# A change to a kernel

A Trainium2 kernel in raw Bass. Each change is traced through the code before it is run; then its result is given, and at the end why.

## The inputs

From the reference program:

~~~python
D_MODEL = 1024
BATCH = 1
SEQ = 256
DEPTH = 2
CHUNK = 64
N_BRANCH = 4
W_BRANCH = 512
LRU_HEADS = 8
LRU_BLOCK = W_BRANCH // LRU_HEADS
LRU_CONV = 4
LRU_C = 8.0
SWA_HEADS = 8
SWA_KV_HEADS = 2
SWA_HEAD_DIM = W_BRANCH // SWA_HEADS
SWA_WINDOW = 128
SWA_PREV_CHUNKS = SWA_WINDOW // CHUNK - 1
ROPE_THETA = 10000.0
MLSTM_HEADS = 4
MLSTM_HEAD_DIM = W_BRANCH // MLSTM_HEADS
CONV_WIDTH = 31
D_FF = 2816
FFN_RESIDUAL = 0.5
PLE_DIM = 256
N_NORMS = 4
LN_EPS = 1e-5
DEEPNORM_ALPHA = (2 * DEPTH) ** 0.25
DEEPNORM_BETA = (8 * DEPTH) ** -0.25
MASK_VALUE = -1e30
_COLS = (W_BRANCH, W_BRANCH,
         SWA_HEADS * SWA_HEAD_DIM, SWA_KV_HEADS * SWA_HEAD_DIM, SWA_KV_HEADS * SWA_HEAD_DIM,
         W_BRANCH, W_BRANCH, W_BRANCH, W_BRANCH, MLSTM_HEADS, MLSTM_HEADS,
         W_BRANCH, W_BRANCH,
         N_BRANCH * D_MODEL)
SPLIT_POINTS = tuple(int(c) for c in np.cumsum(_COLS)[:-1])
N_IN = int(sum(_COLS))
MLSTM_F_COL = SPLIT_POINTS[9]
~~~

The reference program's inputs, by name, type and shape:

~~~text
x: float32 [1, 256, 1024]
p: float32 [2, 1, 256, 256]
ln_g: float32 [2, 4, 1024]
ln_b: float32 [2, 4, 1024]
ffn_w_in: float32 [2, 2, 1024, 5632]
ffn_w_out: float32 [2, 2, 2816, 1024]
w_in: float32 [2, 1024, 8968]
b_in: float32 [2, 8968]
conv_w: float32 [2, 4, 512]
conv_b: float32 [2, 512]
w_rg: float32 [2, 2, 8, 64, 64]
b_rg: float32 [2, 2, 512]
lru_lambda: float32 [2, 512]
sinks: float32 [2, 8]
dw_w: float32 [2, 31, 512]
dw_b: float32 [2, 512]
cln_g: float32 [2, 512]
cln_b: float32 [2, 512]
w_br: float32 [2, 4, 512, 1024]
w_out: float32 [2, 1024, 1024]
ple_w: float32 [2, 256, 1024]
ple_gate_w: float32 [2, 1024, 1024]
ple_gate_b: float32 [2, 1024]
~~~

## The kernel

This version passes the check below. Parts that the changes do not touch are left out, as marked.

~~~python
from contextlib import ExitStack
import numpy as np
import concourse.bass as bass
from concourse import mybir
F32 = mybir.dt.float32
F32R = mybir.dt.float32r
ALU = mybir.AluOpType
ACT = mybir.ActivationFunctionType
AX_X = mybir.AxisListType.X
P = 128
DEPTH = 2
T = 256
TT = T // P
D = 1024
KD = D // P
DFF = 2816
NFF = DFF // 256
W = 512
KW = W // P
NB = 4
L = 64
NCH = T // L
PAD = L
TAPS = 31
LTAPS = 4
HEADS_C = 4
ALPHA = float((2 * DEPTH) ** 0.25)
# ... lines 28 to 51 left out
PC_DB, PC_CG, PC_CLB = 104, 108, 112
ROWS0 = 116
PC_DW = 116
PC_G = PC_DW + TAPS * KW
PC_B = PC_G + 32
PCN = PC_B + 32
# ... lines 58 to 79 left out
def build(nc, x, p, ln_g, ln_b, ffn_w_in, ffn_w_out, w_in, b_in, conv_w, conv_b, w_rg, b_rg,
# ... lines 81 to 83 left out
    with ctx:
        def sb(name, shape, dt=F32):
            return ctx.enter_context(nc.sbuf_tensor(name, shape, dt))
        def sem(name):
            return ctx.enter_context(nc.semaphore(name))
# ... lines 89 to 91 left out
        xtok = sb("xtok", [P, TT, D])
        big = sb("big", [P, 2176])
        r = big[:, 0:TT * D].rearrange("p (t d) -> p t d", t=TT)
        g_bc = sb("g_bc", [P, D])
        b_bc = sb("b_bc", [P, D])
        wide = sb("wide", [P, 2080])
        xT = wide[:, 0:KD * T].rearrange("p (k t) -> p k t", k=KD)
        xhi = sb("xhi", [P, KD, PAD + T], F32R)
        xlo = sb("xlo", [P, KD, PAD + T], F32R)
# ... lines 101 to 104 left out
        S = sb("S", [P, 8, 1024])
        kc = sb("kc", [P, K_N])
        pc = sb("pc", [P, DEPTH, PCN])
# ... lines 108 to 110 left out
        cvb = sb("cvb", [P, W])
# ... lines 112 to 116 left out
        rstd = sb("rstd", [P, TT])
        stats = sb("stats", [P, TT, 2, 6])
        mv = sb("mv", [P, TT, 2])
        lam4 = sb("lam4", [P, DEPTH, KW])
# ... lines 121 to 129 left out
        axp = wide[:, 0:KW * (T + LTAPS - 1)].rearrange("p (m t) -> p m t", m=KW)
        vext = wide[:, 1040:1040 + 1032].rearrange("p (s h e) -> p s h e", s=2, h=4)
        merged = xT
# ... lines 133 to 135 left out
        E1 = b_bc[:, 0:512].rearrange("p (h t) -> p h t", h=4)
# ... lines 137 to 140 left out
        kr = S[:, 3, 0:2 * (PAD + T)].rearrange("p (m t) -> p m t", m=2)
# ... lines 142 to 147 left out
        ps = ctx.enter_context(nc.psum_tensor("ps", [P, 8, 512], F32))
# ... lines 149 to 187 left out
        gb_in = sem("gb_in")
        gelu_made = sem("gelu_made")
        glu_made = sem("glu_made")
        h_made = sem("h_made")
        hc_T = sem("hc_T")
        hc_made = sem("hc_made")
        hhi_made = sem("hhi_made")
# ... lines 195 to 201 stand in the diff
        lay_in = sem("lay_in")
        mean_done = sem("mean_done")
        mhi_made = sem("mhi_made")
        mlo_made = sem("mlo_made")
        num_done = sem("num_done")
        om_made = sem("om_made")
        om_sqrt = sem("om_sqrt")
# ... lines 209 to 231 left out
        rows_in = [sem(f"rows_in{l}") for l in range(DEPTH)]
# ... lines 233 to 240 left out
        u_made = sem("u_made")
        var_made = sem("var_made")
        vec_step = sem("vec_step")
        vw_made = sem("vw_made")
        whi_made = sem("whi_made")
        wlo_made = sem("wlo_made")
# ... lines 247 to 253 stand in the diff
        z_made = sem("z_made")
        zs_made = sem("zs_made")
        phi = bhi[:, 0, 0:2, :]
        plo = blo[:, 0, 0:2, :]
        block = ctx.enter_context(nc.Block())
        @block.sync
        def _(sp):
            def chunk(c, src, shape, j=0):
                slot = c % RING
                if not (isinstance(j, int) and c < RING):
                    sp.wait_ge(wlo_made, RING * j + (c - RING + 1))
# ... lines 265 to 270 left out
                for u in range(2):
                    a = (slice(None), slice(None), u) if len(shape) == 3 else \
                        (slice(None), slice(u * shape[0] // 2, (u + 1) * shape[0] // 2))
                    sp.dma_start(dst[a], src[a]).then_inc(raw_full[slot], 16)
            def tiles(w, k0, kn, c0, cn):
                return w.rearrange("(k p) n -> p k n", p=P)[:, k0:k0 + kn, c0:c0 + cn]
            def ffn(c0, l, f):
# ... lines 278 to 286 left out
                with sp.Fori(1, NFF - 1) as j:
# ... lines 288 to 291 left out
            for t in range(TT):
                sp.dma_start(xtok[:, t, :], x[0, P * t:P * t + P, :]).then_inc(x_in, 16)
            sp.dma_start(kc[:, K_ID:K_ID + P], consts[:, K_ID:K_ID + P]).then_inc(ident_in, 16)
            for l in range(DEPTH):
                base = l * CHUNKS
                ffn(base + AT_FFN1, l, 0)
                for g, off in enumerate(GROUPS):
                    for kk in range(2):
# ... lines 300 to 302 left out
                        else:
                            chunk(c, tiles(w_in[l], 4 * kk, 4, off, W), (4, W))
                c = base + AT_STEP
                for n in ORDER:
                    for hf_ in range(2):
                        for kk in range(2):
                            chunk(c, tiles(w_in[l], 4 * kk, 4, GATES + n * D + hf_ * W, W), (4, W))
                            c += 1
                        chunk(c, tiles(w_br[l, n], 0, 4, hf_ * W, W), (4, W))
                        c += 1
                for kk in range(2):
                    for cg in range(2):
                        chunk(c, tiles(w_out[l], 4 * kk, 4, cg * W, W), (4, W))
                        c += 1
                ffn(base + AT_FFN2, l, 1)
                chunk(base + AT_PW, tiles(ple_w[l], 0, 2, 0, D), (2, D))
                c = base + AT_PG
                for kk in range(2):
# ... lines 321 to 330 stand in the diff
        def _(pool):
            step = [0]
            def link(ins):
                step[0] += 1
                ins.then_inc(pool_step, 1)
                pool.wait_ge(pool_step, step[0])
            def load_gb(l, i):
                for dst, src in ((g_bc, ln_g), (b_bc, ln_b)):
                    pool.dma_start(dst[:, :], src[l, i:i + 1, :].to_broadcast([P, D])).then_inc(gb_in, 16)
            def load_layer(l):
# ... lines 341 to 348 left out
                pool.dma_start(cvb[:, :], b_in[l:l + 1, C_V:C_V + W].to_broadcast([P, W])).then_inc(lay_in, 16)
                pool.dma_start(bvb[:, :], b_in[l:l + 1, B_V:B_V + P].to_broadcast([P, P])).then_inc(lay_in, 16)
                pool.dma_start(snk[:, :], sinks[l:l + 1, :].to_broadcast([P, 8])).then_inc(lay_in, 16)
            def convolution(l):
# ... lines 353 to 355 left out
                for k in range(TAPS):
                    if k == 0:
                        for m in range(n):
                            ins = nc.gpsimd.tensor_scalar(yc[:, m, :], gl[:, m, 0:T], pc[:, l, PC_DW + m:PC_DW + m + 1],
                                                          pc[:, l, PC_DB + m:PC_DB + m + 1], ALU.mult, ALU.add)
                    else:
                        prod = g_bc[:, 0:n * T].rearrange("p (m t) -> p m t", m=n)
                        for m in range(n):
                            w = PC_DW + KW * k + m
                            ins = nc.gpsimd.tensor_scalar(prod[:, m, :], gl[:, m, k:k + T], pc[:, l, w:w + 1], 0.0,
                                                          ALU.mult, ALU.add)
                        link(ins)
                        ins = nc.gpsimd.tensor_tensor(yc[:, 0:n, :], yc[:, 0:n, :], prod, ALU.add)
# ... lines 369 to 371 left out
            nc.gpsimd.memset(xhi[:, :, 0:PAD].bitcast(F32), 0.0)
            nc.gpsimd.memset(xlo[:, :, 0:PAD].bitcast(F32), 0.0)
            nc.gpsimd.memset(half[:, :], -0.5)
            nc.gpsimd.memset(ones_d[:, :], 1.0 / W)
            link(nc.gpsimd.memset(wbd[:, :, :], 0.0))
            for l in range(DEPTH):
# ... lines 378 to 399 left out
            for l in range(DEPTH):
                for i in range(4):
                    nn = 4 * l + i
                    for t in range(TT):
                        pool.wait_ge(var_made, 2 * nn + t + 1)
                        link(nc.gpsimd.tensor_scalar(rstd[:, t:t + 1], mv[:, t, 1:2], EPS, None, ALU.add))
                        nc.gpsimd.tensor_tensor(rstd[:, t:t + 1], rstd[:, t:t + 1], half[:, 0:1],
                                                ALU.pow).then_inc(rstd_made, 1)
                    if i == 1:
# ... lines 409 to 424 stand in the diff
                        load_gb((nn + 1) // 4, (nn + 1) % 4)
                    if i == 1:
                        if l + 1 < DEPTH:
                            load_layer(l + 1)
        @block.scalar
        def _(act):
            made = [0]
            step = [0]
            def link(ins):
                step[0] += 1
                ins.then_inc(act_step, 1)
                act.wait_ge(act_step, step[0])
            def hi(c, j=0, kv=False):
# ... lines 438 to 441 left out
                if kv:
                    src = raw[:, slot, 0:1024].rearrange("p (k n) -> p k n", k=4)
                    dst = whi[:, slot, 0:1536].rearrange("p (k n) -> p k n", k=4)
                    for h in range(2):
                        for u in range(2):
                            nc.scalar.copy(dst[:, :, 128 * h + 64 * u:128 * h + 64 * u + 64],
                                           src[:, :, 64 * h:64 * h + 64])
                    nc.scalar.copy(dst[:, :, 256:384], src[:, :, 128:256]).then_inc(whi_made, 1)
                else:
                    nc.scalar.copy(whi[:, slot, :], raw[:, slot, :]).then_inc(whi_made, 1)
            def his(upto, kv=()):
                while made[0] < min(upto, DEPTH * CHUNKS):
                    hi(made[0], kv=made[0] in kv)
                    made[0] += 1
            def ffn(c0, n0, middle=None):
                def group(n, c, par, j=0):
# ... lines 458 to 462 left out
                    nc.scalar.copy(hhi[:, par, :, :], hf[:, :, :]).then_inc(hhi_made, 1)
# ... lines 464 to 466 left out
                if middle is not None:
                    middle()
                with act.Fori(0, (NFF - 1) // 2) as j:
                    for u in range(2):
                        hi(c + 3 * u, 2 * j)
                        hi(c + 3 * u + 1, 2 * j)
# ... lines 473 to 491 stand in the diff
                                               func, bias=pc[:, l, col + m:col + m + 1])
                ins.then_inc(signal, 1)
            def flat(bank, n):
                return ps[:, bank:bank + n, :].rearrange("p a b -> p (a b)")
            his(1)
            split_x(0)
            for l in range(DEPTH):
                base = l * CHUNKS
                kv = (base + AT_STEP - 2, base + AT_STEP - 1)
                ffn(base + AT_FFN1, 2 * l * NFF)
# ... lines 502 to 508 stand in the diff
                def group(g):
                    his(base + AT_IN + 2 * g + 4, kv)
                    act.wait_ge(chunk_used, base + AT_IN + 2 * g + 2)
                    his(base + AT_IN + 2 * g + 5, kv)
                group(0)
                evac(l, sg, ACT.Sigmoid, bias_col(D_G), 0, sgd_made)
# ... lines 515 to 517 left out
                evac(l, axp[:, :, LTAPS - 1:], ACT.Identity, bias_col(A_X), 0, ax_made)
                act.wait_ge(f_abs, l + 1)
                nc.scalar.activation(S[0:4, 7, 768:1024], S[0:4, 7, 512:768], ACT.Exp, scale=-1.0).then_inc(f_exp, 1)
# ... lines 521 to 524 left out
                evac(l, s4(6), ACT.Identity, bias_col(C_Q), 0, cq_made)
# ... lines 526 to 530 left out
                for m in range(KW):
                    nc.scalar.activation(s4(5)[:, m, :], s4(3)[:, m, :], ACT.Exp, scale=lam4[:, l, m:m + 1])
                for m in range(KW):
                    ins = nc.scalar.activation(s4(0)[:, m, :], s4(3)[:, m, :], ACT.Tanh, scale=lam4[:, l, m:m + 1])
                ins.then_inc(a_made, 1)
                group(5)
                evac(l, s4(7), ACT.Identity, bias_col(C_K), 2, ck_made)
                act.wait_ge(om_made, l + 1)
                nc.scalar.activation(S[:, 0, :], S[:, 3, :], ACT.Sqrt, scale=-1.0).then_inc(om_sqrt, 1)
                act.wait_ge(e_arg, l + 1)
                nc.scalar.activation(S[:, 1, :], S[:, 1, :], ACT.Exp, scale=-1.0)
                nc.scalar.activation(b_bc[:, 0:512], b_bc[:, 0:512], ACT.Exp, scale=-1.0).then_inc(e_made, 1)
                nc.scalar.activation(emm[:, :, :], acol[:, 2:4, :], ACT.Exp, scale=-1.0).then_inc(emm_made, 1)
                group(6)
                act.wait_ge(bA_made, l + 1)
                nc.scalar.copy(bhi[:, 0, :, :], s4(5)).then_inc(bhi_made, 1)
# ... lines 547 to 550 left out
                evac(l, qraw, ACT.Identity, bias_col(B_Q), 0, bq_made)
                group(9)
                evac(l, qraw[:, 4:6, :], ACT.Identity, PC_K2, 2, bk_made, tiles=2)
                for s in range(8):
                    n = ORDER[s // 2]
                    if s == 4:
                        act.wait_ge(chunk_used, base + AT_STEP + 3 * s)
                        act.wait_ge(bD_made, l + 1)
                        nc.scalar.copy(bhi[:, 1, :, :], s4(1)).then_inc(bhi_made, 1)
                    his(base + AT_STEP + 3 * s + 4)
                    if s == 0:
                        act.wait_ge(bC_made, l + 1)
                        nc.scalar.copy(bhi[:, 1, :, :], s4(3)).then_inc(bhi_made, 1)
# ... lines 564 to 567 left out
                    evac(l, sg, ACT.Sigmoid, bias_col(GATES + n * D + (s % 2) * W), 0, sig_made)
                    if s == 1:
                        act.wait_ge(s_done, l + 1)
                        for pr in range(2):
                            ins = nc.scalar.activation(S[:, 6 + pr, :], flat(4 + 2 * pr, 2), ACT.Identity, scale=0.125)
# ... lines 573 to 579 left out
                    if s == 3:
# ... lines 581 to 583 left out
                        for m in range(KW):
                            ins = nc.scalar.activation(s4(1)[:, m, :], yc[:, m, :], ACT.Silu,
                                                       scale=pc[:, l, PC_CG + m:PC_CG + m + 1],
                                                       bias=pc[:, l, PC_CLB + m:PC_CLB + m + 1])
                        ins.then_inc(bD_made, 1)
                    if s == 4:
                        act.wait_ge(p_T, l + 1)
                        for pr in range(2):
                            ins = nc.scalar.copy(S[:, 4 + pr, :], flat(4 + 2 * pr, 2))
                        ins.then_inc(pt_made, 1)
                    if s == 5:
                        act.wait_ge(bB_made, l + 1)
                        nc.scalar.copy(bhi[:, 0, :, :], s4(2)).then_inc(bhi_made, 1)
                for h in range(2):
                    act.wait_ge(prod_made, 8 * l + 7 + h)
# ... lines 599 to 611 stand in the diff
                    z = S[:, 5 + t, W * c:W * c + W]
                    nc.scalar.activation(z, z, ACT.Sigmoid).then_inc(zs_made, 1)
                    if a == 0:
                        his(base + CHUNKS + 1)
                    if a == 2:
# ... lines 617 to 623 stand in the diff
            step = [0]
            def link(ins):
                step[0] += 1
                ins.then_inc(vec_step, 1)
                dve.wait_ge(vec_step, step[0])
            def lo(c, j=0, kv=False):
                slot = c % RING
                dve.wait_ge(whi_made, c + 1 + RING * j)
                if kv:
# ... lines 633 to 635 left out
                    for a, b, w in [(0, 0, 64), (64, 0, 64), (128, 64, 64), (192, 64, 64), (256, 128, 128)]:
                        ins = nc.vector.tensor_tensor(dst[:, :, a:a + w], src[:, :, b:b + w],
                                                      high[:, :, a:a + w].bitcast(F32), ALU.subtract)
                    ins.then_inc(wlo_made, 1)
                else:
                    nc.vector.tensor_tensor(wlo[:, slot, :], raw[:, slot, :], whi[:, slot, :].bitcast(F32),
                                            ALU.subtract).then_inc(wlo_made, 1)
            def los(upto, kv=()):
                while made[0] < min(upto, DEPTH * CHUNKS):
                    lo(made[0], kv=made[0] in kv)
                    made[0] += 1
            def ffn(c0, n0, middle=None):
                def group(n, par):
# ... lines 649 to 655 left out
                    nc.vector.tensor_tensor(hlo[:, par, :, :], hf[:, :, :], hhi[:, par, :, :].bitcast(F32),
                                            ALU.subtract).then_inc(hlo_made, 1)
                los(c0 + 4)
                c = made[0]
                group(n0, 0)
                if middle is not None:
                    middle()
                with dve.Fori(0, (NFF - 1) // 2) as j:
                    for u in range(2):
                        lo(c + 3 * u, 2 * j)
                        lo(c + 3 * u + 1, 2 * j)
# ... lines 667 to 689 stand in the diff
                nn = 4 * l + i
# ... lines 691 to 703 stand in the diff
                    if c == 1:
                        link(ins)
                        nc.vector.bn_aggr(mv[:, t, :], stats[:, t, :, :].rearrange("p a b -> p (a b)")).then_inc(var_made, 1)
                    if a == 2:
                        normalise(0)
# ... lines 709 to 715 stand in the diff
            def ffn_quarters(n, last_chunk):
                def make(a, t, c):
                    if a < 3:
                        dve.wait_ge(down_done, 3 * n + a + 1)
                    else:
                        dve.wait_ge(chunk_used, last_chunk + 1)
                    residual(t, c, ps[:, 4 + 2 * t + c, :])
                return [(t, c, lambda a=a, t=t, c=c: make(a, t, c)) for a, (t, c) in enumerate(BY_TOKENS)]
            def log1p(t, s, e, q, pl, between=None):
                link(nc.vector.tensor_scalar(s, e, 2.0, None, ALU.add))
# ... lines 726 to 729 left out
                if between is not None:
                    between()
                for k in (13, 11, 9, 7, 5, 3):
                    link(nc.vector.scalar_tensor_tensor(pl, pl, 1.0 / k, q, ALU.add, ALU.mult))
                link(nc.vector.scalar_tensor_tensor(t, pl, 1.0, s, ALU.add, ALU.mult))
            def conv_taps(l, k0, k1):
                m = KW - 1
                for k in range(k0, k1):
                    w = pc[:, l, PC_DW + KW * k + m:PC_DW + KW * k + m + 1]
                    src = gl[:, m, k:k + T]
                    if k == 0:
                        ins = nc.vector.tensor_scalar(yc[:, m, :], src, w, pc[:, l, PC_DB + m:PC_DB + m + 1],
                                                      ALU.mult, ALU.add)
                    else:
                        ins = nc.vector.scalar_tensor_tensor(yc[:, m, :], src, w, yc[:, m, :], ALU.mult, ALU.add)
# ... lines 745 to 748 left out
            def branch_low(slot, src, count):
                dve.wait_ge(bhi_made, count)
                nc.vector.tensor_tensor(blo[:, slot, :, :], src, bhi[:, slot, :, :].bitcast(F32),
                                        ALU.subtract).then_inc(blo_made, 1)
            def merged_low(l, h):
                dve.wait_ge(mhi_made, 2 * l + h + 1)
                nc.vector.tensor_tensor(xlo[:, 4 * h:4 * h + 4, PAD:PAD + T], merged[:, 4 * h:4 * h + 4, :],
                                        xhi[:, 4 * h:4 * h + 4, PAD:PAD + T].bitcast(F32),
                                        ALU.subtract).then_inc(mlo_made, 1)
                los(l * CHUNKS + AT_OUT + 2 + h)
            def parameters():
                for l in range(DEPTH):
                    dve.wait_ge(prow_T, l + 1)
                    nc.vector.tensor_copy(pc[:, l, 0:ROWS0], ps[:, 2 + l, 0:ROWS0])
                    nc.vector.tensor_copy(pc[:, l, ROWS0:PC_G], ps[:, 2 + l, P:P + TAPS * KW])
                    nc.vector.tensor_copy(pc[:, l, PC_G:PCN], ps[:, 2 + l, 2 * P:2 * P + 64]).then_inc(pc_made, 1)
            def decay_arguments():
                dve.wait_ge(pc_made, DEPTH)
                for l in range(DEPTH):
                    lam = pc[:, l, PC_LAM:PC_LAM + 4]
# ... lines 769 to 771 left out
                    if l + 1 < DEPTH:
                        link(ins)
                    else:
                        ins.then_inc(lam_abs, 1)
            def recurrence_rates():
                dve.wait_ge(lam_exp, 1)
                log1p(spt[:, 4, :], spt[:, 2, :], spt[:, 1, :], spt[:, 3, :], spt[:, 4, :])
                link(nc.vector.tensor_scalar(spt[:, 4, :], spt[:, 4, :], 2.0, None, ALU.mult))
                link(nc.vector.tensor_tensor(spt[:, 4, :], spt[:, 4, :], spt[:, 5, :], ALU.add))
# ... lines 781 to 787 stand in the diff
                ffn(base + AT_FFN1, 2 * l * NFF)
                los(base + AT_IN + 1)
                if l == 0:
                    parameters()
                norm(l, 0, ffn_quarters(2 * l, base + AT_IN - 1), base + AT_IN + 2)
                if l == 0:
                    decay_arguments()
                def group(g):
                    los(base + AT_IN + 2 * g + 4, kv)
                    dve.wait_ge(chunk_used, base + AT_IN + 2 * g + 2)
# ... lines 798 to 804 stand in the diff
                if l == 0:
                    recurrence_rates()
                los(base + AT_IN + 4, kv)
                rw = [S[0:4, 7, 256 * k:256 * k + 256] for k in range(4)]
                rt = [S[0:4, 6, 256 * k:256 * k + 256] for k in range(4)]
                group(1)
                dve.wait_ge(sgd_made, l + 1)
                for m in range(KW):
                    ins = nc.vector.scalar_tensor_tensor(
                        gl[:, m, TAPS - 1:], ps[:, 2 + m // 2, 256 * (m % 2):256 * (m % 2) + 256],
                        pc[:, l, bias_col(D_A) + m:bias_col(D_A) + m + 1], sg[:, m, :], ALU.add, ALU.mult)
# ... lines 816 to 820 left out
                nc.vector.tensor_scalar(rw[0], ps[0:4, 7, 0:256], bif[:, 0:1], None, ALU.add)
                link(nc.vector.tensor_scalar(rw[1], ps[0:4, 7, 256:512], bif[:, 1:2], None, ALU.add))
# ... lines 823 to 828 left out
                link(nc.vector.scalar_tensor_tensor(rw[1], rt[3], -2.0, rw[1], ALU.mult, ALU.add))
                link(nc.vector.tensor_tensor_scan(rt[0], kc[0:4, K_ONE:K_ONE + T], rw[1], 0.0, ALU.mult, ALU.add))
                link(nc.vector.tensor_tensor(rows[:, 0, :], rw[0], rt[0], ALU.subtract))
                link(nc.vector.tensor_tensor_scan(rows[:, 1, :], rows[:, 0, :], rows[:, 0, :], 0.0, ALU.max, ALU.max))
                nc.vector.tensor_tensor(rows[:, 2, :], rows[:, 1, :], rt[0], ALU.add).then_inc(rows_made, 1)
                group(3)
                dve.wait_ge(ax_made, l + 1)
                for k in range(LTAPS):
                    for m in range(KW):
                        u = s4(1)[:, m, :]
                        w = pc[:, l, PC_CW + KW * k + m:PC_CW + KW * k + m + 1]
                        if k == 0:
                            ins = nc.vector.tensor_scalar(u, axp[:, m, 0:T], w, pc[:, l, PC_CB + m:PC_CB + m + 1],
                                                          ALU.mult, ALU.add)
                        else:
                            ins = nc.vector.scalar_tensor_tensor(u, axp[:, m, k:k + T], w, u, ALU.mult, ALU.add)
# ... lines 845 to 854 left out
                nc.vector.scalar_tensor_tensor(S[:, 3, :], S[:, 3, :], 1.0, S[:, 0, :], ALU.add,
# ... lines 856 to 858 left out
                for h in range(4):
                    mt = ps[:, 5 + h // 2, 256 * (h % 2):256 * (h % 2) + 256]
                    nc.vector.tensor_scalar(E0[:, h, :], mt, acol[:, 0, h:h + 1], 0.0, ALU.subtract, ALU.max)
                    ins = nc.vector.tensor_scalar(E1[:, h, :], mt[:, P:T], acol[:, 1, h:h + 1], 0.0,
                                                  ALU.subtract, ALU.max)
                ins.then_inc(e_arg, 1)
                group(6)
                for t in range(TT):
                    ins = nc.vector.tensor_tensor(
                        vext[:, t, :, 0:P], ps[:, t, :].rearrange("p (h e) -> p h e", h=4),
                        cvb[:, :].rearrange("p (h e) -> p h e", h=4), ALU.add)
# ... lines 870 to 872 left out
                for m in range(KW):
                    ins = nc.vector.tensor_tensor_scan(s4(3)[:, m, :], s4(5)[:, m, :], s4(4)[:, m, :], 0.0,
                                                       ALU.mult, ALU.add)
# ... lines 876 to 907 left out
                nc.vector.tensor_tensor(vw[:, :, :], ps[:, 3, :].rearrange("p (c e) -> p c e", c=NCH),
                                        bvb[:, :].unsqueeze(1).to_broadcast([P, NCH, P]), ALU.add).then_inc(vw_made, 1)
                for s in range(8):
# ... lines 911 to 913 left out
                    if s == 0:
# ... lines 915 to 926 left out
                        nc.vector.memset(kr[:, :, 0:PAD], 0.0)
                        link(nc.vector.tensor_tensor(qraw, qraw, cos.to_broadcast([P, 6, T]), ALU.mult))
                        for g in range(2):
                            a, b = (q[:, 2 * g:2 * g + 2, :].rearrange("p h (c q) -> p c h q", c=NCH) for q in (qraw, qrot))
                            nc.vector.tensor_tensor(qr[:, g], a, b, ALU.add)
                        nc.vector.tensor_tensor(kr[:, :, PAD:], qraw[:, 4:6, :], qrot[:, 4:6, :], ALU.add).then_inc(rope_made, 1)
                    if s == 2:
# ... lines 934 to 946 left out
                        nc.vector.tensor_tensor(soft[:, 2, :], sk[:, :], soft[:, 1, :], ALU.subtract)
                        pf = S[:, 6:8, :].rearrange("p a (h j) -> p (a h) j", h=8)
                        nc.vector.tensor_tensor(pf, pf, soft[:, 1, :].unsqueeze(2).to_broadcast([P, 16, P]),
                                                ALU.subtract).then_inc(p_arg, 1)
# ... lines 951 to 954 left out
                        nc.vector.tensor_tensor(yc, yc, ps[:, 4, 0:256].unsqueeze(1).to_broadcast([P, KW, T]),
                                                ALU.subtract).then_inc(d_made, 1)
                    if s == 3:
                        dve.wait_ge(p_exp, l + 1)
                        link(nc.vector.tensor_reduce(soft[:, 0, :], pf, AX_X, ALU.add))
                        link(nc.vector.tensor_tensor(soft[:, 0, :], soft[:, 0, :], soft[:, 3, :], ALU.add))
# ... lines 961 to 965 left out
                        nc.vector.tensor_scalar(S[:, 1, 0:256], ps[:, 5, 0:256], EPS, None, ALU.add).then_inc(dvar_made, 1)
# ... lines 967 to 984 left out
                    else:
                        dve.wait_ge(prod_made, 8 * l + s)
                        link(nc.vector.tensor_tensor(S[:, 3, :], br, S[:, 0, :], ALU.mult))
                        nc.vector.tensor_tensor(half_m, half_m, S[:, 3, :], ALU.add).then_inc(prod_made, 1)
# ... lines 989 to 998 left out
                def embed():
# ... lines 1000 to 1003 left out
                    nc.vector.tensor_tensor(plo, pT.rearrange("p (k t) -> p k t", k=2), phi.bitcast(F32),
                                            ALU.subtract).then_inc(plo_made, 1)
# ... lines 1006 to 1010 left out
                def gate(a):
# ... lines 1012 to 1016 left out
                    nc.vector.tensor_tensor(S[:, 5 + t, W * c:W * c + W], ps[:, 2 + 2 * t + c, :],
                                            S[:, 4, W * c:W * c + W], ALU.add).then_inc(z_made, 1)
                def embedded(a, t, c):
                    if a == 0:
                        gate(0)
                    if a < 3:
                        gate(a + 1)
                    if a == 0:
                        los(base + CHUNKS + 1)
                    e = S[:, 5 + t, W * c:W * c + W]
                    dve.wait_ge(zs_made, 4 * l + a + 1)
                    link(nc.vector.tensor_tensor(e, e, ps[:, 6 * t + c, :], ALU.mult))
# ... lines 1029 to 1040 stand in the diff
            def mm3(dst, a_hi, a_lo, b_hi, b_lo, start, stop):
                nc.tensor.matmul(dst, a_hi, b_hi, start=start, stop=False, skip_group_check=True)
                nc.tensor.matmul(dst, a_hi, b_lo, start=False, stop=False, skip_group_check=True)
                return nc.tensor.matmul(dst, a_lo, b_hi, start=False, stop=stop, skip_group_check=True)
            def weights(c, k, n):
                slot = c % RING
                return [w[:, slot, 0:k * n].rearrange("p (k n) -> p k n", k=k) for w in (whi, wlo)]
# ... lines 1048 to 1051 left out
            def x_high(n, k):
                pe.wait_ge(xhi_made, 4 * n + k // 2 + 1)
            def fresh_chunk(c, kk, n, cols, banks, first, last, signal=None):
# ... lines 1055 to 1063 left out
                for m in range(4):
# ... lines 1065 to 1069 left out
                    if m == 1 and signal is not None:
                        ins.then_inc(signal, 1)
                ins.then_inc(chunk_used, 1)
            def cm_chunk(c, kk, bank, bh, bl, first=True, last=True, fresh=None):
                if fresh is not None:
                    slot = c % RING
                    fresh_chunk(c, kk, fresh, lambda w, k, m: w[:, slot, W * k + P * m:W * k + P * m + P],
# ... lines 1077 to 1080 left out
                w, v = weights(c, 4, W)
# ... lines 1082 to 1088 left out
            def tm_chunk(c, kk, kn, bank, cgs, ah, al, first, last, signal=None):
                w, v = weights(c, kn, W * len(cgs))
                for t in range(TT):
                    for i, cg in enumerate(cgs):
                        for k in range(kn):
                            ins = mm3(ps[:, bank + 2 * t + cg, :],
                                      ah(kk + k)[:, P * t:P * t + P], al(kk + k)[:, P * t:P * t + P],
                                      w[:, k, W * i:W * i + W], v[:, k, W * i:W * i + W],
                                      start=first and k == 0, stop=last and k == kn - 1)
                        if (t, cg) != (1, 1) and signal is not None:
                            ins.then_inc(signal, 1)
                ins.then_inc(chunk_used, 1)
            def tm_one(c, kk, bank, cg, signal=None, fresh=None):
                chunk_ready(c)
                w, v = weights(c, 4, W)
                for t in range(TT):
                    if t == 1 and fresh is not None:
# ... lines 1106 to 1110 left out
                    if t == 0 and signal is not None:
                        ins.then_inc(signal, 1)
                ins.then_inc(chunk_used, 1)
            def ffn(c0, n0, version, middle=None, late=None):
                def gate_up(n, c, j=0, fresh=False):
                    if fresh:
                        if n > 0:
                            pe.wait_ge(h_made, 2 * n)
                        for kk in range(2):
                            slot = (c + kk) % RING
                            fresh_chunk(c + kk, kk, version,
                                        lambda w, k, m: w[:, slot, W * k + 256 * (m % 2) + P * (m // 2):
                                                          W * k + 256 * (m % 2) + P * (m // 2) + P],
# ... lines 1124 to 1147 left out
                if middle is not None:
# ... lines 1149 to 1153 left out
                        gate_up(2 * j + (n0 + 2 + u), c0 + 5 + 3 * u, 2 * j)
                        down(2 * j + (n0 + 1 + u), c0 + 7 + 3 * u, (1 + u) % 2, False, False, 2 * j)
                if late is not None:
                    late()
                gate_up(n0 + NFF - 1, c0 + 3 * (NFF - 1) - 1)
                down(n0 + NFF - 2, c0 + 3 * (NFF - 1) + 1, (NFF - 2) % 2, False, False)
                down(n0 + NFF - 1, c0 + FFN_CHUNKS - 1, (NFF - 1) % 2, False, True, signal=down_done)
# ... lines 1161 to 1168 stand in the diff
                                                  src[:, t, P * k:P * k + P], ident)
                        if t == 1 and k % 2 == 1:
                            ins.then_inc(xhat_T, 1)
            def parameters():
                for l in range(DEPTH):
                    prow = S[:, 2 + 3 * l:5 + 3 * l, 0:P]
                    pe.wait_ge(rows_in[l], 256)
# ... lines 1176 to 1180 left out
            pe.wait_ge(ident_in, 16)
            pe.wait_ge(x_in, 32)
            turn_x(0, xtok)
            for l in range(DEPTH):
                base = l * CHUNKS
                nn = 4 * l
# ... lines 1187 to 1193 stand in the diff
                    off = GROUPS[g]
                    bank = 2 * (g % 2)
                    if out_by[g] is not None:
                        pe.wait_ge(*out_by[g])
                    for kk in range(2):
                        c = base + AT_IN + 2 * g + kk
                        if off == C_V:
                            chunk_ready(c)
                            w, v = weights(c, 4, W)
                            for t in range(TT):
# ... lines 1204 to 1208 left out
                        elif off == "kv":
# ... lines 1210 to 1216 left out
                            for ch in range(NCH):
                                for k in range(4):
                                    ins = mm3(ps[:, bank + 1, P * ch:P * ch + P],
                                              xhi[:, 4 * kk + k, L * ch:L * ch + P], xlo[:, 4 * kk + k, L * ch:L * ch + P],
                                              w[:, k, 256:384], v[:, k, 256:384],
                                              start=kk == 0 and ch == 0 and k == 0, stop=kk == 1 and k == 3)
                            ins.then_inc(chunk_used, 1)
                        else:
                            cm_chunk(c, kk, bank, xh, xl, first=kk == 0, last=kk == 1,
                                     fresh=nn + 1 if g == 0 else None)
                def mm(dst, a, b, start=True, stop=True):
# ... lines 1228 to 1233 stand in the diff
                                 start=k == 0, stop=k == KD - 1)
                ins.then_inc(if_done, 1)
                group(1)
                pe.wait_ge(ifc_made, l + 1)
                for g in range(2):
                    for t in range(TT):
                        ins = nc.tensor.transpose(ps[0:4, 7, 256 * g + P * t:256 * g + P * t + P],
# ... lines 1241 to 1255 left out
                for t in range(TT):
# ... lines 1257 to 1274 left out
                for t in range(TT):
# ... lines 1276 to 1283 left out
                for h in range(4):
                    for t in range(TT):
# ... lines 1286 to 1345 left out
                        pe.wait_ge(vw_made, l + 1)
                    else:
                        pe.wait_ge(prod_made, 8 * l + s)
                    slot = (0, 1, 1, 0)[s // 2]
                    cm_chunk(base + AT_STEP + 3 * s + 2, 0, 2, bhi[:, slot, :, :], blo[:, slot, :, :])
                for kk in range(2):
# ... lines 1352 to 1358 stand in the diff
                        for t in range(TT):
                            ins = nc.tensor.transpose(ps[:, 2, 256 * k + P * t:256 * k + P * t + P],
                                                      S[:, 3, 256 * t + P * k:256 * t + P * k + P], ident)
                    ins.then_inc(p_turned, 1)
                ffn(base + AT_FFN2, (2 * l + 1) * NFF, nn + 2, middle=embedding_input)
                def embedding(t):
                    w, v = weights(base + AT_PW, 2, D)
                    for cg in range(2):
                        for k in range(2):
                            ins = mm3(ps[:, 6 * t + cg, :], phi[:, k, P * t:P * t + P], plo[:, k, P * t:P * t + P],
                                      w[:, k, W * cg:W * cg + W], v[:, k, W * cg:W * cg + W], start=k == 0, stop=k == 1)
                    return ins
                chunk_ready(base + AT_PW)
# ... lines 1372 to 1378 stand in the diff
                        if kk == 0:
                            x_ready(nn + 3, 2)
# ... lines 1381 to 1387 stand in the diff
def kernel(**inputs):
    import concourse.bacc as bacc
    from concourse.bass_utils import run_bass_kernel_spmd
    nc = bacc.Bacc("TRN2", target_bir_lowering=False, num_devices=1)
    arrays = {f"in_{n}": np.ascontiguousarray(inputs[n]) for n in _INS}
    arrays["in_consts"] = constants()
# ... lines 1394 to 1399 left out
~~~

## The check

Each version is built for the chip and then run in the instruction-level simulator with its race detector on. The run must end, and the outputs must be finite and agree with the reference within bounds. A version can fail by a data race, a semaphore race, a deadlock, NaN or inf, wrong values, a read of memory that it has not written, or a refusal by the build. The simulator fills memory that was never written with NaN and refuses most reads of bytes that still belong to an earlier tile.

## Change 1, to the kernel above

~~~diff
--- before.py
+++ after.py
@@ -195,7 +195,6 @@
         hlo_made = sem("hlo_made")
         if_done = sem("if_done")
         kq_done = sem("kq_done")
-        last_made = sem("last_made")
         lam_abs = sem("lam_abs")
         lam_exp = sem("lam_exp")
         lam_made = sem("lam_made")
@@ -247,7 +246,6 @@
         xT_made = sem("xT_made")
         x_in = sem("x_in")
         xhat_T = sem("xhat_T")
-        xhat_made = sem("xhat_made")
         xhi_made = sem("xhi_made")
         xlo_made = sem("xlo_made")
         xtok_made = sem("xtok_made")
@@ -321,10 +319,10 @@
                     for cg in range(2):
                         chunk(c, tiles(ple_gate_w[l], 4 * kk, 4, cg * W, W), (4, W))
                         c += 1
-            sp.wait_ge(xtok_made, 8 * DEPTH - 1)
+            sp.wait_ge(xtok_made, 16 * DEPTH - 2)
             sp.dma_start(out[0, 0:P, :], xtok[:, 0, :]).then_inc(out_done, 16)
             for h in range(2):
-                sp.wait_ge(last_made, h + 1)
+                sp.wait_ge(xtok_made, 16 * DEPTH - 1 + h)
                 sp.dma_start(out[0, P:T, W * h:W * h + W], xtok[:, 1, W * h:W * h + W]).then_inc(out_done, 16)
             sp.wait_ge(out_done, 48)
         @block.gpsimd
@@ -409,16 +407,10 @@
                         pool.dma_start(S[:, 3, 0:512].rearrange("p (t d) -> p t d", t=TT),
                                        p[l, 0].rearrange("(t p) d -> p t d", p=P)).then_inc(p_in, 16)
                         pool.dma_start(S[:, 4, :], ple_gate_b[l:l + 1, :].to_broadcast([P, D])).then_inc(pb_in, 16)
-                    pool.wait_ge(gb_in, 32 * (nn + 1))
-                    for t in range(TT if nn < 4 * DEPTH - 1 else 1):
-                        pool.wait_ge(xhat_made, 3 * nn + 2 * t + 1)
-                        link(nc.gpsimd.tensor_tensor(xtok[:, t, :], r[:, t, :], g_bc[:, :], ALU.mult))
-                        ins = nc.gpsimd.tensor_tensor(xtok[:, t, :], xtok[:, t, :], b_bc[:, :], ALU.add)
-                        ins.then_inc(xtok_made, 1)
                     if i == 0:
                         convolution(l)
                     if nn < 4 * DEPTH - 1:
-                        pool.wait_ge(xtok_made, 2 * (nn + 1))
+                        pool.wait_ge(xtok_made, 4 * (nn + 1))
                         if i == 0:
                             pool.wait_ge(conv_made, l + 1)
                             pool.wait_ge(sc_made, l + 1)
@@ -473,19 +465,11 @@
                         group(2 * j + (n0 + 1 + u), c0 + 3 + 3 * u, (1 + u) % 2, 2 * j)
                         hi(c + 3 * u + 2, 2 * j)
                 made[0] += FFN_CHUNKS - 3
-            def split_x(n, l=None, i=None):
+            def split_x(n):
                 for b in range(4):
                     act.wait_ge(xhat_T, 4 * n + b + 1)
-                    if l is None:
-                        ins = nc.scalar.copy(xhi[:, 2 * b:2 * b + 2, PAD:PAD + T],
-                                             ps[:, 2 + b, :].rearrange("p (k t) -> p k t", k=2))
-                    else:
-                        for k in (2 * b, 2 * b + 1):
-                            g = PC_G + 8 * i + k
-                            ins = nc.scalar.activation(xhi[:, k, PAD:PAD + T],
-                                                       ps[:, 2 + b, 256 * (k % 2):256 * (k % 2) + 256], ACT.Identity,
-                                                       scale=pc[:, l, g:g + 1], bias=pc[:, l, g + 32:g + 33])
-                    ins.then_inc(xhi_made, 1)
+                    half_x = ps[:, 2 + b, :].rearrange("p (k t) -> p k t", k=2)
+                    nc.scalar.copy(xhi[:, 2 * b:2 * b + 2, PAD:PAD + T], half_x).then_inc(xhi_made, 1)
             def evac(l, dst, func, col, bank, signal, tiles=KW):
                 for m in range(tiles):
                     ins = nc.scalar.activation(dst[:, m, :], ps[:, bank + m // 2, 256 * (m % 2):256 * (m % 2) + 256],
@@ -502,7 +486,7 @@
                 his(base + AT_IN + 3)
                 if l == 0:
                     act.wait_ge(pc_made, DEPTH)
-                split_x(4 * l + 1, l, 0)
+                split_x(4 * l + 1)
                 if l == 0:
                     act.wait_ge(lam_abs, 1)
                     nc.scalar.activation(spt[:, 1, :], spt[:, 0, :], ACT.Exp, scale=-1.0).then_inc(lam_exp, 1)
@@ -599,13 +583,13 @@
                     nc.scalar.copy(xhi[:, 4 * h:4 * h + 4, PAD:PAD + T], merged[:, 4 * h:4 * h + 4, :]).then_inc(mhi_made, 1)
                     his(base + AT_OUT + 2 + h)
                 his(base + AT_FFN2 + 3)
-                split_x(4 * l + 2, l, 1)
+                split_x(4 * l + 2)
                 def embed():
                     act.wait_ge(pT_made, l + 1)
                     nc.scalar.copy(phi, S[:, 3, 512:1024].rearrange("p (k t) -> p k t", k=2)).then_inc(phi_made, 1)
                 ffn(base + AT_FFN2, (2 * l + 1) * NFF, embed)
                 his(base + AT_PW + 3)
-                split_x(4 * l + 3, l, 2)
+                split_x(4 * l + 3)
                 his(base + CHUNKS)
                 for a, (t, c) in enumerate(BY_COLUMNS):
                     act.wait_ge(z_made, 4 * l + a + 1)
@@ -617,7 +601,7 @@
                         his(base + CHUNKS + 2)
                 if l + 1 < DEPTH:
                     his(base + CHUNKS + 3)
-                    split_x(4 * l + 4, l, 3)
+                    split_x(4 * l + 4)
         @block.vector
         def _(dve):
             made = [0]
@@ -667,23 +651,16 @@
                         group(2 * j + (n0 + 1 + u), (1 + u) % 2)
                         lo(c + 3 * u + 2, 2 * j)
                 made[0] += FFN_CHUNKS - 3
-            def make_xT(n, l=None, i=None):
-                def low(b):
-                    nc.vector.tensor_tensor(xlo[:, 2 * b:2 * b + 2, PAD:PAD + T], xT[:, 2 * b:2 * b + 2, :],
+            def make_low(n, whole=False):
+                for b in range(4):
+                    dve.wait_ge(xhi_made, 4 * n + b + 1)
+                    nc.vector.tensor_tensor(xlo[:, 2 * b:2 * b + 2, PAD:PAD + T],
+                                            ps[:, 2 + b, :].rearrange("p (k t) -> p k t", k=2),
                                             xhi[:, 2 * b:2 * b + 2, PAD:PAD + T].bitcast(F32),
                                             ALU.subtract).then_inc(xlo_made, 1)
-                for b in range(4):
-                    dve.wait_ge(xhi_made, 4 * n + b + 1)
-                    if l is None:
-                        ins = nc.vector.tensor_copy(wide[:, W * b:W * b + W], ps[:, 2 + b, :])
-                    else:
-                        for k in (2 * b, 2 * b + 1):
-                            g = PC_G + 8 * i + k
-                            ins = nc.vector.tensor_scalar(xT[:, k, :], ps[:, 2 + b, 256 * (k % 2):256 * (k % 2) + 256],
-                                                          pc[:, l, g:g + 1], pc[:, l, g + 32:g + 33], ALU.mult, ALU.add)
-                    ins.then_inc(xT_made, 1)
-                    dve.wait_ge(xT_made, 4 * n + b + 1)
-                    low(b)
+                if whole:
+                    for b in range(4):
+                        nc.vector.tensor_copy(wide[:, W * b:W * b + W], ps[:, 2 + b, :]).then_inc(xT_made, 1)
             def half_of(a, t, c):
                 return a[:, t, W * c:W * c + W]
             def norm(l, i, quarters, upto):
@@ -691,13 +668,19 @@
                 if nn == 0:
                     dve.wait_ge(x_in, 32)
                 else:
-                    dve.wait_ge(xtok_made, 2 * nn)
+                    dve.wait_ge(xtok_made, 4 * nn)
                 def normalise(t):
+                    dve.wait_ge(gb_in, 32 * (nn + 1))
+                    dve.wait_ge(var_made, 2 * nn + t + 1)
+                    for c in range(2):
+                        ins = nc.vector.scalar_tensor_tensor(half_of(r, t, c), half_of(r, t, c), mv[:, t, 0:1],
+                                                             g_bc[:, W * c:W * c + W], ALU.subtract, ALU.mult)
+                        link(ins)
                     dve.wait_ge(rstd_made, 2 * nn + t + 1)
-                    for c in range(1 + t):
-                        part = r[:, t, :] if t == 0 else half_of(r, t, c)
-                        nc.vector.tensor_scalar(part, part, mv[:, t, 0:1], rstd[:, t:t + 1],
-                                                ALU.subtract, ALU.mult).then_inc(xhat_made, 1)
+                    for c in range(2):
+                        nc.vector.scalar_tensor_tensor(half_of(xtok, t, c), half_of(r, t, c), rstd[:, t:t + 1],
+                                                       b_bc[:, W * c:W * c + W], ALU.mult,
+                                                       ALU.add).then_inc(xtok_made, 1)
                 for a, (t, c, make) in enumerate(quarters):
                     make()
                     ins = nc.vector.bn_stats(stats[:, t, c, :], half_of(r, t, c))
@@ -709,7 +692,7 @@
                 normalise(1)
                 los(upto)
                 if nn < 4 * DEPTH - 1:
-                    make_xT(nn + 1, l, i)
+                    make_low(nn + 1, whole=i == 0)
             def residual(t, c, acc):
                 link(nc.vector.scalar_tensor_tensor(half_of(r, t, c), half_of(xtok, t, c), ALPHA, acc,
                                                     ALU.mult, ALU.add))
@@ -781,7 +764,7 @@
                 nc.vector.tensor_scalar(lam4[:, :, :].rearrange("p l m -> p (l m)"), spt[:, 4, :], -8.0, None,
                                         ALU.mult).then_inc(lam_made, 1)
             los(1)
-            make_xT(0)
+            make_low(0)
             for l in range(DEPTH):
                 base = l * CHUNKS
                 kv = (base + AT_STEP - 2, base + AT_STEP - 1)
@@ -798,7 +781,7 @@
                 los(base + AT_IN + 3, kv)
                 dve.wait_ge(if_done, l + 1)
                 nc.vector.tensor_copy(ifc[:, :], ps[:, 6, 0:16]).then_inc(ifc_made, 1)
-                dve.wait_ge(xtok_made, 2 * (4 * l + 1))
+                dve.wait_ge(xtok_made, 4 * (4 * l + 1))
                 nc.vector.memset(gl[:, :, 0:TAPS - 1], 0.0)
                 nc.vector.memset(axp[:, :, 0:LTAPS - 1], 0.0)
                 nc.vector.memset(vext[:, :, :, P:P + 1], 1.0).then_inc(pads_made, 1)
@@ -1029,12 +1012,6 @@
                     residual(t, c, e)
                 norm(l, 3, [(t, c, lambda a=a, t=t, c=c: embedded(a, t, c)) for a, (t, c) in enumerate(BY_COLUMNS)],
                      base + CHUNKS + 2)
-            dve.wait_ge(gb_in, 32 * 4 * DEPTH)
-            for c in range(2):
-                dve.wait_ge(xhat_made, 12 * DEPTH - 1 + c)
-                link(nc.vector.tensor_tensor(half_of(xtok, 1, c), half_of(r, 1, c), g_bc[:, W * c:W * c + W], ALU.mult))
-                nc.vector.tensor_tensor(half_of(xtok, 1, c), half_of(xtok, 1, c), b_bc[:, W * c:W * c + W],
-                                        ALU.add).then_inc(last_made, 1)
         @block.tensor
         def _(pe):
             xh, xl = xhi[:, :, PAD:PAD + T], xlo[:, :, PAD:PAD + T]
@@ -1161,8 +1138,8 @@
             def turn_x(n, src):
                 for t in range(TT):
                     for k in range(KD):
-                        if n > 0 and (k == 0 or t == 1 and k == 4):
-                            pe.wait_ge(xhat_made, 3 * (n - 1) + 1 + t + (k > 0))
+                        if n > 0 and k % 4 == 0:
+                            pe.wait_ge(xtok_made, 4 * (n - 1) + 2 * t + 1 + k // 4)
                         if n > 0 and n % 4 == 0 and t == 0 and k == 4:
                             pe.wait_ge(z_made, n)
                         ins = nc.tensor.transpose(ps[:, 2 + k // 2, 256 * (k % 2) + P * t:256 * (k % 2) + P * t + P],
@@ -1187,7 +1164,7 @@
                 ffn(base + AT_FFN1, 2 * l * NFF, nn, late=parameters if l == 0 else None)
                 if l == 0:
                     pe.wait_ge(pc_made, DEPTH)
-                turn_x(nn + 1, r)
+                turn_x(nn + 1, xtok)
                 out_by = [None, None, (sgd_made, l + 1), (glu_made, l + 1), (ax_made, l + 1), (gelu_made, l + 1),
                           (cq_made, l + 1), (ck_made, l + 1), (cv_made, l + 1), (co_made, l + 1)]
                 def group(g):
@@ -1228,6 +1205,7 @@
                     return nc.tensor.matmul(dst, a, b, start=start, stop=stop, skip_group_check=True)
                 group(0)
                 pe.wait_ge(lay_in, 112 * (l + 1))
+                pe.wait_ge(xT_made, 4 * (l + 1))
                 for t in range(TT):
                     for k in range(KD):
                         ins = mm(ps[:, 6, 8 * t:8 * t + 8], xT[:, k, P * t:P * t + P], wif[:, k, :],
@@ -1352,7 +1330,7 @@
                     pe.wait_ge(mlo_made, 2 * l + kk + 1)
                     for cg in range(2):
                         tm_one(base + AT_OUT + 2 * kk + cg, kk, 4, cg, mix_done if kk == 1 else None)
-                turn_x(nn + 2, r)
+                turn_x(nn + 2, xtok)
                 def embedding_input():
                     pe.wait_ge(p_in, 16 * (l + 1))
                     for k in range(2):
@@ -1372,7 +1350,7 @@
                 pe.wait_ge(plo_made, l + 1)
                 pe.wait_ge(h_made, 2 * (2 * l + 2) * NFF)
                 embedding(0)
-                turn_x(nn + 3, r)
+                turn_x(nn + 3, xtok)
                 embedding(1).then_inc(chunk_used, 1)
                 for kk in range(2):
                     for cg in range(2):
@@ -1381,7 +1359,7 @@
                         tm_one(base + AT_PG + 2 * kk + cg, kk, 2, cg, pg_done if kk == 1 else None,
                                fresh=(nn + 3, 4 + 2 * cg) if kk == 0 else None)
                 if l + 1 < DEPTH:
-                    turn_x(nn + 4, r)
+                    turn_x(nn + 4, xtok)
 _INS = ["x", "p", "ln_g", "ln_b", "ffn_w_in", "ffn_w_out", "w_in", "b_in", "conv_w", "conv_b", "w_rg",
         "b_rg", "lru_lambda", "sinks", "dw_w", "dw_b", "cln_g", "cln_b", "w_br", "w_out", "ple_w",
         "ple_gate_w", "ple_gate_b"]
~~~

### Trace

1. Hunks in order.
- Semaphores `last_made` and `xhat_made` are removed.
- SP: the output waits move to `xtok_made` at 16·DEPTH−2 = 30, then 31 and 32.
- Pool: the gain/bias block on `xtok` goes, with its `gb_in` and `xhat_made` waits; the wait before `load_gb` becomes 4(nn+1).
- ACT `split_x`: a plain copy of bank 2+b into `xhi`, at all call sites.
- DVE `make_low`: `xlo` = bank 2+b − `xhi`; with `whole`, four copies of banks 2..5 into `wide`, raising `xT_made`.
- DVE `norm`: entry wait 4·nn; `normalise` writes `r`, then `xtok`, four `xtok_made` increments per norm.
- DVE: wait before the pad memsets becomes 4(4l+1); the tail block is removed.
- PE: `turn_x` waits on `xtok_made` and reads `xtok`; new `pe.wait_ge(xT_made, 4 * (l + 1))`.

2. `xtok_made` counts. DVE alone raises it. Norm nn gives 4nn+1 (t0,c0), 4nn+2 (t0,c1), 4nn+3 (t1,c0), 4nn+4 (t1,c1). Eight norms end at 32. SP at 30 = 4·7+2 has `xtok[:, 0, :]` whole; 31 and 32 match the halves of t=1. `turn_x(1)`: k=0,t=0 waits 1 for columns 0..511; k=4 waits 2; t=1 waits 3 and 4. `turn_x(7)` waits 25..28, which norm 6 gives. Every count matches.

3. `xT_made`. `whole=i == 0` fires once per layer with four increments: 4 after layer 0, 8 after layer 1, equal to the PE wait 4(l+1). DVE reaches those copies after `xhi_made` 4n+4, which needs nothing that PE does after `turn_x`. PE's `group(0)` needs `xlo_made`, raised before the copies. No cycle forms. Any other wait on `xT_made` in the left-out lines is not printed.

4. `normalise` on DVE. `dve.wait_ge(var_made, 2 * nn + t + 1)` covers `mv[:, t, 0:1]` from `bn_aggr`. Each update of `r` is followed by `link(ins)`, so the read of `r` in the second loop is ordered. `rstd_made` 2nn+t+1 covers `rstd`. All operands are SBUF from partition 0. The value is (r−mean)·g·rstd + b, the layer norm.

5. Does `normalise(t)` overwrite `xtok` under `residual`? `residual` reads `half_of(xtok, t, c)` and is linked. `normalise(0)` runs at a == 2, when both t=0 quarters must be done for `mv[:, 0]` to exist. In either order its t=0 reads are complete. Quarter a=3 reads t=1, which only `normalise(1)` writes, after the link. Against PE: `turn_x(n)` reads `xtok`, and DVE passes `xhi_made` 4n+4 in `make_low`, behind `xhat_T`, before the next norm writes. That chain closes it.

6. `gb_in`. `dve.wait_ge(gb_in, 32 * (nn + 1))` needs both DMAs of load nn. Load nn+1 is issued after `pool.wait_ge(xtok_made, 4 * (nn + 1))`, so no later DMA can fill the count early. That same wait protects `g_bc` and `b_bc` from the next load while `normalise` reads them.

7. `convolution(l)` writes `g_bc` as scratch: `prod = g_bc[:, 0:n * T]`. The removed Pool block held `pool.wait_ge(gb_in, 32 * (nn + 1))`, the `xhat_made` waits, and the linked Pool reads of `g_bc`, all ahead of `convolution(l)`. Now DVE reads `g_bc`, and the printed Pool wait on `xtok_made` comes after the convolution. Its opening waits, lines 353 to 355, are left out. It reads `gl[:, m, k:k + T]`, which DVE writes after `group(1)`, and DVE gets there only after `dve.wait_ge(xtok_made, 4 * (4 * l + 1))`. Any wait that makes `gl` valid therefore also follows the reads of `g_bc`. The `E1` writes into `b_bc` come later on DVE, behind the same wait.

8. PSUM banks 2..5 on ACT and DVE. ACT reads bank 2+b, raises `xhi_made`, and DVE then reads that bank while ACT moves to the next. The `whole` copies come after `xhi_made` 4n+4, when ACT has left all four banks. ACT and DVE never share a bank here.

9. PSUM banks 2..5 against PE writes. Before the change each bank's DVE read came ahead of `xT_made` and then `low(b)`, so `xlo_made` 4n+b+1 implied the bank was free. Now `xlo_made` covers only the subtraction, and the `whole` copies read banks 2..5 afterwards. What does PE write meanwhile? `group(0)` has `bank = 2 * (g % 2)` = 0, tiles at `bank + m // 2`, so banks 0 and 1. Next comes `pe.wait_ge(xT_made, 4 * (l + 1))`, then bank 6, then `group(1)` on banks 2 and 3. That wait closes the suspicion. For norms without `whole`, the subtraction is the last read and carries `xlo_made` itself.

10. `wide` is shared by `xT`, `axp`, `vext`, `merged`. The copies write `wide[:, 0:2048]`. The pad memsets write `axp[:, :, 0:3]` (columns 0..2, 259..261, 518..520, 777..779) and `vext[:, :, :, 128]` (columns 1040+129j+128, for example 1168). These overlap the copies of b=0, 1 and 2. Between them DVE runs `dve.wait_ge(if_done, l + 1)`; `if_done` follows PE's matmuls that waited on `xT_made`. The copies are complete and PE's reads of `xT` are done before the memsets.

11. Earlier users of `wide` before the layer-1 copies: `merged` read by ACT (`mhi_made`) and by `merged_low` (`mlo_made`), both three norms earlier, with PE waiting `mlo_made` and the norms waiting on PE. That order holds. `xT` is no longer written at n=0, 2, 3, 4, 6, 7; the printed PE read of `xT` is only the `wif` matmul, after the whole copy. `merged` is written by its own branch steps; its first write is in left-out lines.

12. `r` and `big`. PE no longer reads `r`; its last reader is DVE's second loop, which signals `xtok_made`. The memset of `gl` pads follows `xtok_made` 4(4l+1), covering the reads of `r` should `gl` share `big`. The next norm's writes of `r` follow `dve.wait_ge(xtok_made, 4 * nn)`. Other left-out users of `big` reach it through `xlo_made`, downstream of `turn_x` and so of `xtok_made`.

13. Dropped self-wait `dve.wait_ge(xT_made, ...)` guarded the read of `xT` in `low`; the subtraction now reads PSUM, one PSUM input and one SBUF input, which the Trainium skill's page "PSUM — Partial Sum Buffer" allows for VectorE. Bank data is ordered by `xhat_T` through ACT's `xhi_made`. `xhi` and `xlo` keep float32r outputs, as in the former n=0 path. Values: banks now hold the transposed final `xtok`, so no gain or bias is applied twice.

14. Pool's write of `rstd[:, t]` for norm nn+1 waits `var_made`, raised after DVE passed `xtok_made` 4(nn+1), so the earlier read is done. `bn_aggr` into `mv` follows the same entry wait.

15. Weighing. Counts agree, the arithmetic is unchanged, and no printed access is unordered. The riskiest new access is the trailing copy from banks 2..5 into `wide`, closed by `pe.wait_ge(xT_made, 4 * (l + 1))` before `group(1)`. Second is the scratch write of `g_bc` in `convolution`, resting on its unprinted wait for `gl`. The version should pass.

Verdict before the run: it passes the check (chance of passing: 77 in 100).

### Result

The version passed the check. It also gave the right result on a Trainium2 chip.

## Why change 1 passed

A near version failed with a data race:

~~~text
PsumBankConflict: PSUM bank conflict (core 0): DVE READ(ps) and the earlier Activation READ(ps) both use PSUM bank 2, partitions 0-31, and nothing orders them: the earlier instruction is Activation instruction #75 and engine DVE is only synchronized with Activation instructions through #74.
Prior Instruction I-1296 : ACT TensorCopy out=[dt.float32@wide_set:[[2080, 128], [1, 512]]] in=[dt.float32@ps_set+1024:[[4096, 128], [1, 512]]]  update:S[xT_made]++1
[cut]
~~~

From that version to this one:

~~~diff
--- before.py
+++ after.py
@@ -466,11 +466,9 @@
                         hi(c + 3 * u + 2, 2 * j)
                 made[0] += FFN_CHUNKS - 3
-            def split_x(n, whole=False):
+            def split_x(n):
                 for b in range(4):
                     act.wait_ge(xhat_T, 4 * n + b + 1)
                     half_x = ps[:, 2 + b, :].rearrange("p (k t) -> p k t", k=2)
                     nc.scalar.copy(xhi[:, 2 * b:2 * b + 2, PAD:PAD + T], half_x).then_inc(xhi_made, 1)
-                    if whole:
-                        nc.scalar.copy(xT[:, 2 * b:2 * b + 2, :], half_x).then_inc(xT_made, 1)
             def evac(l, dst, func, col, bank, signal, tiles=KW):
                 for m in range(tiles):
@@ -489,5 +487,5 @@
                 if l == 0:
                     act.wait_ge(pc_made, DEPTH)
-                split_x(4 * l + 1, whole=True)
+                split_x(4 * l + 1)
                 if l == 0:
                     act.wait_ge(lam_abs, 1)
@@ -654,5 +652,5 @@
                         lo(c + 3 * u + 2, 2 * j)
                 made[0] += FFN_CHUNKS - 3
-            def make_low(n):
+            def make_low(n, whole=False):
                 for b in range(4):
                     dve.wait_ge(xhi_made, 4 * n + b + 1)
@@ -661,4 +659,7 @@
                                             xhi[:, 2 * b:2 * b + 2, PAD:PAD + T].bitcast(F32),
                                             ALU.subtract).then_inc(xlo_made, 1)
+                if whole:
+                    for b in range(4):
+                        nc.vector.tensor_copy(wide[:, W * b:W * b + W], ps[:, 2 + b, :]).then_inc(xT_made, 1)
             def half_of(a, t, c):
                 return a[:, t, W * c:W * c + W]
@@ -692,5 +693,5 @@
                 los(upto)
                 if nn < 4 * DEPTH - 1:
-                    make_low(nn + 1)
+                    make_low(nn + 1, whole=i == 0)
             def residual(t, c, acc):
                 link(nc.vector.scalar_tensor_tensor(half_of(r, t, c), half_of(xtok, t, c), ALPHA, acc,
~~~

The delicate place is PSUM banks 2..5 after `turn_x`, which ScalarE and VectorE both read. The rule comes from the Trainium skill's page "PSUM — Partial Sum Buffer": two engines on one bank and quadrant at once collide, reads against reads included. The message agrees.

`then_inc(xhi_made, 1)` sits on ScalarE's last read of bank 2+b, and `dve.wait_ge(xhi_made, 4 * n + b + 1)` precedes VectorE's subtraction. The `whole` copies run on VectorE after the wait at b=3, when ScalarE has left all four banks.

The near version made that copy on ScalarE: `nc.scalar.copy(xT[:, 2 * b:2 * b + 2, :], half_x).then_inc(xT_made, 1)` read bank 2 again after `xhi_made` was raised. The message names it: I-1296, an ACT copy from `ps` into `wide` updating `xT_made`, Activation instruction #75, while DVE was synchronized only through #74, likely the `xhi` copy. The DVE read is cut from the message; it is likely the subtraction in `make_low` at b=0. On the chip the page gives this pair an error and mostly wrong reads (not run).

The trailing copies outlast `xlo_made`; `pe.wait_ge(xT_made, 4 * (l + 1))` keeps `group(1)` off banks 2 and 3 until they end. Its removal is not run.

The trace in hindsight. The forecast was right. Step 8 decided it: the `whole` copies come after `xhi_made` 4n+4, the order the near version lacked; step 9 closed the PE side. Step 15 ranked the trailing copies against PE's write riskiest, but the recorded failure lay with the ScalarE/VectorE pair.

Step 11 is false in "three norms earlier": `merged` is read between norms 0 and 1, and the layer-1 copies follow norm 4, so four norms (1 to 4) intervene. The order holds.

Step 10 leaves out b=3: the `vext` columns 1555, 1684, 1813 and 1942 lie in its range 1536..2047. The `if_done` wait covers that copy as well. Step 15's "the arithmetic is unchanged" holds for the formula only: the gain is now multiplied in before `rstd`, and gain and bias come before the transpose, so rounding may differ.

Step 7 rested on the left-out waits of `convolution`, step 12 could not see whether `gl` shares `big`, steps 3 and 11 leaned on unprinted lines. The race detector reported nothing there, and the chip run gave the right result.

To carry over. When a second read of a PSUM bank is added or moved between ScalarE and VectorE, check that what the other engine waits on covers the last read of that bank: an increment attached to that read, to a later compute instruction or to a drain of the same engine, or a chain of waits that starts from one of these, since two reads on one bank and quadrant also collide. Then check that TensorE's next write to the bank waits on that last read too.
